# A change to a kernel

A Trainium2 kernel in raw Bass. Each change is traced through the code before it is run; then its result is given, and at the end why.

## The inputs

From the reference program:

~~~python
D_MODEL = 1024
BATCH = 1
SEQ = 512
DEPTH = 1
GRID_W = 64
CTX_LEN = 256
DN_HEADS = 4
DN_DK = 128
DN_DV = 128
DN_QK = DN_HEADS * DN_DK
DN_WIDTH = DN_HEADS * DN_DV
DN_CONV_DIM = 2 * DN_QK + DN_WIDTH
SHORT_CONV = 7
CHUNK = 64
CF_CH = 512
CF_K = 31
D_MIX = DN_WIDTH + CF_CH
OFF_Z = DN_CONV_DIM
OFF_BA = OFF_Z + DN_WIDTH
OFF_CF = OFF_BA + 4 * DN_HEADS
D_IN = OFF_CF + 2 * CF_CH
N_EXPERTS = 64
TOP_K = 6
N_GROUPS = 8
TOPK_GROUPS = 4
D_EXPERT = 256
D_SHARED = 256
ROUTED_SCALE = 2.5
MOE_BLOCK = 128
EPS = 1e-6
SSM_GROUP = 16
SSM_WIDTH = D_MODEL // 2
SSM_GROUPS = SSM_WIDTH // SSM_GROUP
SSM_STATE = 64
CONV_WIDTH = D_MODEL
CONV_K = 3
D_FF = 4 * D_MODEL
NORM_EPS = 1e-6
DT_MIN = 1e-3
DT_MAX = 1e-1
SPLIT_SIZES = (SSM_WIDTH, CONV_WIDTH, CONV_WIDTH, CONV_WIDTH, D_MODEL, D_MODEL)
IN_COLS = sum(SPLIT_SIZES)
SPLIT_POINTS = tuple(int(v) for v in np.cumsum(SPLIT_SIZES)[:-1])
_drawn_inputs = setup_inputs
def setup_inputs(seed=0):
    out = dict(first_inputs(seed))
    for name, value in second_inputs(seed + 1).items():
        if name != "x":
            out[name + "_2"] = value
    return out
def setup_inputs(seed=0):
    import zlib
    import numpy as np
    out = dict(_drawn_inputs(seed))
    spreads = {}
    factors = {'c_ctx': 3.91,
     'cf_ln_g': 2.912,
     'cf_ln_b': 3.62,
     'norm_mix_g_2': 3.038,
     'b_in_2': 3.031,
     'lam_re_2': 64.0,
     'lam_im_2': 38.272,
     'log_dt_2': 39.616,
     'ssm_b_re_2': 54.24,
     'ssm_b_im_2': 54.4,
     'ssm_c_re_2': 54.728,
     'ssm_c_im_2': 53.432,
     'conv_b_2': 24.565,
     'norm_mlp_g_2': 12.962,
     'norm_final_g_2': 8.083,
     'ssm_d_2': 8.0}
    for name, (base, spread) in spreads.items():
        noise = np.random.default_rng([zlib.crc32(name.encode()), seed]).standard_normal(out[name].shape)
        drawn = base * np.exp(spread * noise) if base else spread * noise
        out[name] = jnp.asarray(drawn.astype(out[name].dtype))
    for name, factor in factors.items():
        out[name] = (out[name] * factor).astype(out[name].dtype)
    return out
~~~

## The kernel

This version passes the check below. Parts that the changes do not touch are left out, as marked.

~~~python
import concourse.bass as bass
from concourse import mybir
from contextlib import ExitStack
F32 = mybir.dt.float32
U32 = mybir.dt.uint32
I32 = mybir.dt.int32
ALU = mybir.AluOpType
ACT = mybir.ActivationFunctionType
AX = mybir.AxisListType
P = 128
D = 1024
KD = D // P
T_X, T_C = 512, 256
# ... lines 14 to 18 left out
BLK = HEADS * CHUNK
# ... lines 20 to 27 left out
N_EXP, TOP_K, N_GRP, GRP, KEEP_GRP = 64, 6, 8, 8, 4
# ... lines 29 to 57 left out
def build(nc, a, out, h2d, yd):
    ctx = ExitStack()
    with ctx:
# ... lines 61 to 63 left out
        def S(name):
            if name not in sems:
                sems[name] = nc.alloc_semaphore(f"{PHASES[phase[0]]}_{name}")
            return sems[name]
        top = [0]
        def at(off, n):
            assert off + n <= 53184, (off, n)
            top[0] = max(top[0], off + n)
            return arena[:, off:off + n]
        bank = [ctx.enter_context(nc.psum_tensor(f"bank{i}", [P, 512], F32)) for i in range(8)]
# ... lines 74 to 83 left out
        o += 12 * LC
        XR_AT = o
        x_raw = at(o, NT * D).rearrange("p (t d) -> p t d", t=NT)
        kn = at(o, NT * HP).rearrange("p (t c) -> p t c", t=NT)
        vt = at(o + NT * HP, NT * HP).rearrange("p (t c) -> p t c", t=NT)
        qn = at(o + 2 * NT * HP, NT_X * HP).rearrange("p (t c) -> p t c", t=NT_X)
        o += 2 * NT * HP + NT_X * HP
        modrow = at(o, 4 * D).rearrange("p (r d) -> p r d", r=4)
        o += 4 * D
        SZ_AT = o
        sz = at(o, 4 * 512).rearrange("p (h t) -> p h t", h=4)
        o += 4 * 512
        yc = at(o, 4 * 512).rearrange("p (h t) -> p h t", h=4)
        o += 4 * 512
        cols = at(o, N_COLS)
        o += N_COLS
        ident = at(o, P); o += P
        ones = at(o, P); o += P
        upto = at(o, 2 * P).rearrange("p (d c) -> p d c", d=2); o += 2 * P
        lvlc = at(o, 2 * 6 * CHUNK).rearrange("p (d l c) -> p d l c", d=2, l=6)
        pair = at(o + 768, 4 * CHUNK).rearrange("p (d w c) -> p d w c", d=2, w=2)
        negm = at(o + 1024, 2 * CHUNK).rearrange("p (d c) -> p d c", d=2)
        gcs_all = at(o + 1152, 48).rearrange("p (d t h) -> p d t h", d=2, t=NT)
        glx = at(o + 1200, 96).rearrange("p (c t d h) -> p c t d h", c=2, t=NT, d=2)
        eg_all = at(o + 1296, 48).rearrange("p (d t h) -> p d t h", d=2, t=NT)
        bge = at(o + 1344, 48).rearrange("p (d t h) -> p d t h", d=2, t=NT)
        swap = at(o + 1392, P)
# ... lines 111 to 117 stand in the diff
        TE = [TB + 512 * i for i in range(11)]
        def blocks(*offs):
            return [at(off, 512) for off in offs]
        cbqd = blocks(TE[8], TE[9])
        ett1 = blocks(TE[2], TE[3])
        mm_ = blocks(TE[4], TE[5])
        kbg = blocks(TE[0], TE[1])
        itlt = [blocks(R2[0], R2[1]), blocks(TA[7], TA[8])]
        xy = [blocks(R2[2], R2[3]), blocks(TA[9], TE[10])]
        vb = [blocks(R2[4], R2[5]), blocks(TE[6], TE[7])]
        kd = [blocks(R2[6], R2[7]), blocks(TA[0], TA[1])]
        wT = blocks(TA[2], TA[3])
        qdT = [blocks(TA[4], TA[5]), blocks(TA[10], TA[11])]
        vn = at(TA[6], 512)
        def h4(ap):
            return ap.rearrange("p (h c) -> p h c", h=HEADS)
        def hw(ap):
            return ap.rearrange("p (h w c) -> p h w c", h=HEADS, w=2)
        def rows64(c):
            return slice(CHUNK * c, CHUNK * c + CHUNK)
        def hd(h):
            return slice(h * P, (h + 1) * P)
        def hc(h, base=0):
            return slice(base + h * CHUNK, base + (h + 1) * CHUNK)
        def chunk_of(l, j):
            return j if l == 0 else 1 - j
        def col(name, i=0, n=1):
            s, _ = COLS[name]
            return cols[:, s + i:s + i + n]
# ... lines 147 to 153 stand in the diff
        mc = take(32).rearrange("p (i s) -> p i s", s=2)
        scg = take(16).rearrange("p (k s) -> p k s", s=2)
        ba = take(NT * 16).rearrange("p (t d w h) -> p t d w h", t=NT, d=2, w=2)
        bg = take(NT * 16).rearrange("p (t d w h) -> p t d w h", t=NT, d=2, w=2)
        beta, gg = bg[:, :, :, 0, :], bg[:, :, :, 1, :]
        g1 = take(NT * 8).rearrange("p (t d h) -> p t d h", t=NT, d=2)
        g2 = take(NT * 8).rearrange("p (t d h) -> p t d h", t=NT, d=2)
        nal = take(8)
        ssq = take(8)
        rq = take(8)
        rq2 = take(8)
        so = take(16); so2 = take(16); so3 = take(16)
        rowb = take(16)
        eps1, epsP, one1 = take(1), take(1), take(1)
        sq_cf = at(WCH + 2048, 2048).rearrange("p (j t) -> p j t", j=4)
        cv = ring[1][:, 0:2048].rearrange("p (j t) -> p j t", j=4)
        o = RING * WCH + KD * (T_C + T_X) + 12 * LC
        xr = at(o, NT_X * D).rearrange("p (t d) -> p t d", t=NT_X)
        heads = at(o + 4096, KD * T_X).rearrange("p (k t) -> p k t", k=KD)
        h2 = at(o + 12288, NT_X * D).rearrange("p (t d) -> p t d", t=NT_X)
        h2T = at(o + 4096, KD * T_X).rearrange("p (k t) -> p k t", k=KD)
        sq4 = at(TB, 2048)
        cen = ring[1][:, 0:2048].rearrange("p (j t) -> p j t", j=4)
        wo1 = at(RING * WCH + KD * (T_C + T_X), WCH).rearrange("p (k c) -> p k c", k=KD)
        rst = at(2 * WCH, 512)
        gtmp = [at(2 * WCH + 512 + 512 * i, 512) for i in range(2)]
        gffn = at(2 * WCH + 2048, D)
        cols2 = at(TB, N_COLS2)
        o = TB + N_COLS2
        def col2(name, i=0, n=1):
            b, _ = COLS2[name]
            return cols2[:, b + i:b + i + n]
        padb = [at(TB + 784 * i, LC + 2 * PAD) for i in range(2)]
        acc = [at(TB + 1568 + 784 * i, LC) for i in range(2)]
        csp = at(TB + 3648, KD * 32).rearrange("p (k c) -> p k c", k=KD)
        parts = [at(TB + 3904 + 512 * i, 512) for i in range(2)]
        wbap = acc[0][:, 0:KD * 32].rearrange("p (k c) -> p k c", k=KD)
        ba_part = acc[1][:, 0:T_C + T_X]
        pick16 = at(TB + 1568 + 784 + T_C + T_X, 16)
        rslot = [at(SZ_AT, WCH), at(XR_AT, WCH)]
        sq_t = [at(TB + 512 * i, 512) for i in range(2)]
        sg_t = at(TB + 3136, 512)
        junk = [at(tmpA + D * i, D) for i in range(2)]
        tokT = slice(T_C, T_C + T_X)
        tokX = slice(PAD + T_C, PAD + T_C + T_X)
        def bc(ap, shape):
            return ap.to_broadcast(shape)
        LOADS = [("wmod", j) for j in range(4)] + [("win", j) for j in range(6)] + [("wout", 0), ("wout", 1)]
        SLOTS = [0, 1, 2, 0, 1, 2, 0, 1, 2, 0, 0, 1]
        NTH = [SLOTS[:n + 1].count(SLOTS[n]) for n in range(12)]
# ... lines 204 to 209 stand in the diff
            s = t * P if t < NT_C else PAD + t * P
            return slice(s, s + P)
        def end_phase():
            nc.all_engine_barrier()
            nc.clear_and_free_semaphores(list(sems.values()))
            nc.all_engine_barrier()
            sems.clear()
            phase[0] += 1
        with nc.Block() as block:
            @block.sync
            def _(sp):
                sp.dma_start(cs, a["cT"]).then_inc(S("c_in"), 16)
                sp.dma_start(cols, a["cols"]).then_inc(S("cols_in"), 16)
                def spent(n):
                    if n < 4:
                        return S("modcol_mm"), n + 1
                    if n < 7:
                        return S("qkv_mm"), 4 * (n - 3)
                    return S("zcf_mm"), 4 * (n - 6)
                def wload(n):
                    before = [m for m in range(n) if SLOTS[m] == SLOTS[n]]
                    if before:
                        sp.wait_ge(*spent(before[-1]))
                    name, j = LOADS[n]
                    sp.dma_start(ring[SLOTS[n]], a[name][j]).then_inc(S(f"w_in{SLOTS[n]}"), 16)
                def rload(r):
                    if r == 1:
                        sp.wait_ge(S("tp_mm"), 2 * KD)
# ... lines 238 to 243 stand in the diff
                sp.dma_start(x_raw[:, 0:NT_C, :], a["ctx"].rearrange("(t p) d -> p t d", p=P)).then_inc(S("ctx_in"), 16)
                wload(2)
                wload(3)
# ... lines 247 to 253 stand in the diff
                    rload(r)
# ... lines 255 to 260 stand in the diff
                    sp.wait_ge(S(f"gram{l}"), 6)
                sp.dma_start(wo1.rearrange("p k c -> p (k c)"), a["wout"][1]).then_inc(S("wo1_in"), 16)
                for l in range(2):
                    sp.wait_ge(S(f"kd{l}"), 6)
                    sp.wait_ge(S(f"kbg{l}"), 6)
                    sp.wait_ge(S(f"vb{l}"), 6)
                sp.dma_start(xr, a["x"].rearrange("(t p) d -> p t d", p=P)).then_inc(S("xr_in"), 16)
                sp.wait_ge(S("ws_mm"), 10)
                sp.dma_start(gffn, a["rows"][ROWS["g_ffn"][0]:ROWS["g_ffn"][0] + D].partition_broadcast(P)).then_inc(S("gffn_in"), 16)
            @block.tensor
            def _(pe):
                def arrived(n):
                    pe.wait_ge(S(f"w_in{SLOTS[n]}"), 16 * NTH[n])
                    return ring[SLOTS[n]].rearrange("p (k c) -> p k c", k=KD)
                def quarters(b, w):
                    for step in range(2):
                        for j in range(4):
                            k = 2 * j + step
                            mm = pe.matmul(b[32 * j:32 * j + 32, :], csp[:, k, :], w[:, k, :], start=(step == 0), stop=(step == 1))
                    return mm
                pe.wait_ge(S("cs"), 1)
                for n in range(4):
                    w = arrived(n)
                    if n >= 2:
                        pe.wait_ge(S("part"), n - 1)
                    quarters(bank[5 + n % 2], w).then_inc(S("modcol_mm"), 1)
                    pe.wait_ge(S("part"), n + 1)
                    if n == 0:
# ... lines 289 to 291 left out
                    for m in range(4):
                        mm = pe.transpose(bank[7][:, m * P:(m + 1) * P], parts[n % 2][:, m * P:(m + 1) * P], ident)
# ... lines 294 to 300 left out
                    if u == 1:
                        pe.wait_ge(S("xn"), NT)
                    if u >= 4:
                        pe.wait_ge(S(("hT_x", "hT_c")[u % 2]), u // 2 - 1)
                    for j, t in enumerate(tiles):
                        mm = pe.transpose(bank[1 + u % 4][:, j * P:(j + 1) * P], x_raw[:, t, k * P:(k + 1) * P], ident)
                    mm.then_inc(S("tp_mm"), 1)
                pe.wait_ge(S("hT_x"), KD)
                pe.wait_ge(S("hT_c"), KD)
                pe.wait_ge(S("wbap"), 1)
                for step in range(2):
                    for j in range(4):
                        k = 2 * j + step
                        pe.matmul(bank[5][32 * j:32 * j + 32, :], wbap[:, k, :], hT[:, k, T_C:], start=(step == 0), stop=(step == 1))
                for step in range(2):
                    for j in range(4):
                        k = 2 * j + step
                        mm = pe.matmul(bank[6][32 * j:32 * j + 32, 0:T_C], wbap[:, k, :], hT[:, k, 0:T_C], start=(step == 0), stop=(step == 1))
                mm.then_inc(S("bap_mm"), 1)
                def heads_in():
                    pe.wait_ge(S("ba_part"), 2)
                    pe.wait_ge(S("pick16"), 1)
                    for t in range(NT):
                        mm = pe.matmul(bank[0][:, t * 16:(t + 1) * 16], ba_part[:, t * P:(t + 1) * P], pick16, start=True, stop=True)
                    mm.then_inc(S("ba_mm"), 1)
                def modrow_part(r):
                    pe.wait_ge(S(f"r_in{r % 2}"), 16 * (r // 2 + 1))
# ... lines 328 to 338 stand in the diff
                    bx, bcx = bank[1 + 2 * (m % 2)], bank[2 + 2 * (m % 2)]
                    if m >= 2:
                        pe.wait_ge(S("qkv_cp"), m - 1)
                    for k in range(KD):
                        lhs = w[:, k, (m % 4) * P:(m % 4 + 1) * P]
                        mm = pe.matmul(bx[:, 0:T_X], lhs, hT[:, k, T_C:], start=(k == 0), stop=(k == KD - 1))
                        if m >= 4:
                            mm = pe.matmul(bcx[:, 0:T_C], lhs, hT[:, k, 0:T_C], start=(k == 0), stop=(k == KD - 1))
# ... lines 347 to 365 stand in the diff
                        pe.wait_ge(S("yc"), (g - 7) // 2 + 1)
                    for k in range(KD):
                        mm = pe.matmul(b[:, :], w[:, k, (g % 4) * P:(g % 4 + 1) * P], hT[:, k, T_C:],
                                       start=(k == 0), stop=(k == KD - 1))
                    mm.then_inc(S("zcf_mm"), 1)
                def tokens(t):
                    for w3 in range(3):
                        if w3 == 0 and t < NT_C:
                            continue
                        pe.wait_ge(S("qkv_silu"), 4 * (w3 + 1))
                        if t == 0 and w3 == 1:
                            pe.wait_ge(S("qkv_cp"), 12)
                        if t >= 1:
                            pe.wait_ge(S("kqn"), t)
                            pe.wait_ge(S("vt"), t)
                        for h in range(HEADS):
                            mm = pe.transpose(bank[w3][:, h * P:(h + 1) * P], qkvT[:, 4 * w3 + h, tok(t)], ident)
                    mm.then_inc(S("tm_mm"), 1)
                def normed(t):
                    if t >= 1:
                        pe.wait_ge(S("kqT"), t)
                    pe.wait_ge(S("kqn"), t + 1)
                    for h in range(HEADS):
                        mm = pe.transpose(bank[3][:, h * P:(h + 1) * P], kn[:, t, h * P:(h + 1) * P], ident)
                    if t == NT_C:
                        pe.wait_ge(S("gcs"), 1)
                    if t >= NT_C:
# ... lines 393 to 598 left out
                for k in range(4, KD):
                    pe.wait_ge(S("cfh"), k - 3)
                    for t in range(NT_X):
                        pe.matmul(bank[t][:, :], heads[:, k, t * P:(t + 1) * P], w[:, k, :], start=(k == 4), stop=False)
                pe.wait_ge(S("onr"), 1)
                pe.wait_ge(S("cmask"), 1)
                for h in range(HEADS):
                    for a in range(4):
                        lo, hi = min(MIX[a]), max(MIX[a])
                        view = bank[4 + h][:, :].rearrange("p (b c) -> p b c", c=CHUNK)[:, lo:hi + 1:hi - lo, :]
                        mm = pe.matmul(view, o_acc[:, a, hd(h)], ident if MIX[a][0] == lo else swap, start=True, stop=True)
                    mm.then_inc(S("hd_mm"), 1)
                for t in range(NT_X):
                    for k in range(4):
                        if t == 0:
                            pe.wait_ge(S("hd"), k + 1)
                        mm = pe.matmul(bank[t][:, :], heads[:, k, t * P:(t + 1) * P], w[:, k, :], start=False, stop=(k == 3))
                    mm.then_inc(S("wo_mm"), 1)
                pe.wait_ge(S("wo1_in"), 16)
                for t in range(NT_X):
                    for k in range(KD):
                        mm = pe.matmul(bank[4 + t][:, :], heads[:, k, t * P:(t + 1) * P], wo1[:, k, :], start=(k == 0), stop=(k == KD - 1))
                    mm.then_inc(S("wo_mm"), 1)
            @block.scalar
            def _(act):
                act.wait_ge(S("c_in"), 16)
                act.wait_ge(S("csp0"), 1)
# ... lines 626 to 632 stand in the diff
                        act.wait_ge(S("ss"), t - NT_C - 1 if t >= NT_C else t + 3)
                    act.activation(junk[t % 2], x_raw[:, t, :], ACT.Square, accum_out=ss[:, t:t + 1]).then_inc(S("ss"), 1)
                def col_part(n):
                    act.wait_ge(S("modcol_mm"), n + 1)
                    if n >= 2:
                        act.wait_ge(S("modcol_tp"), n - 1)
                    part(n, bank[5 + n % 2])
                col_part(0)
                act.wait_ge(S("x_in"), 16)
                for t in range(NT_C, NT):
                    square(t)
                act.wait_ge(S("ss"), NT_X)
                act.wait_ge(S("consts"), 1)
                act.activation(rt[:, NT_C:NT], ss[:, NT_C:NT], ACT.Sqrt, scale=1.0 / D, bias=eps1).then_inc(S("rt"), 1)
                col_part(1)
                act.wait_ge(S("ctx_in"), 16)
                for t in range(NT_C):
                    square(t)
                act.wait_ge(S("ss"), NT)
                act.activation(rt[:, 0:NT_C], ss[:, 0:NT_C], ACT.Sqrt, scale=1.0 / D, bias=eps1).then_inc(S("rt"), 1)
                col_part(2)
                col_part(3)
                act.wait_ge(S("scg"), 1)
                for k in range(KD):
                    act.wait_ge(S("tp_mm"), 2 * k + 1)
                    act.activation(hT[:, k, T_C:], bank[1 + 2 * k % 4][:, :], ACT.Identity, scale=scg[:, k, 0:1],
                                   bias=mc[:, k, 0:1]).then_inc(S("hT_x"), 1)
                act.wait_ge(S("padz"), 2)
                for m in range(13):
# ... lines 662 to 676 left out
                    if 1 <= m <= 8:
                        act.wait_ge(S("modrow_mm"), m)
                        part(3 + m, bank[5 + (m - 1) % 2])
# ... lines 680 to 819 left out
            def _(dve):
                count = {}
                def link(ins, signal="dve_chain"):
                    count[signal] = count.get(signal, 0) + 1
                    ins.then_inc(S(signal), 1)
                    dve.wait_ge(S(signal), count[signal])
# ... lines 826 to 829 left out
                def modcol(n):
                    dve.wait_ge(S("modcol_tp"), n + 1)
                    v = bank[7][:, :].rearrange("p (m j r) -> p m r j", m=4, j=4)
                    dve.tensor_reduce(mc[:, 4 * n:4 * n + 4, :], v[:, :, 0:2, :], AX.X, ALU.add).then_inc(S("modcol_rd"), 1)
# ... lines 834 to 838 left out
                dve.tensor_reduce(pick16, ident.rearrange("p (j c) -> p c j", j=4)[:, 0:16, :], AX.X, ALU.add).then_inc(S("pick16"), 1)
# ... lines 840 to 866 left out
                    dve.memset(padb[i][:, 0:PAD], 0.0)
                    dve.memset(padb[i][:, PAD + T_C:2 * PAD + T_C], 0.0)
                    dve.memset(padb[i][:, 2 * PAD + T_C + T_X:], 0.0).then_inc(S("padz"), 1)
                mid = CF_K // 2
                def conv_step(j, off):
                    if off == 0:
                        if j == 0:
                            dve.wait_ge(S("zcf_mm"), 4)
                        dve.wait_ge(S("yc"), j + 1)
                        dve.tensor_scalar(cv[:, j, :], yc[:, j, :], col("cf_w", j * CF_K + mid), col("cf_b", j), ALU.mult, ALU.add).then_inc(S("cv_a"), 1)
                        return
                    n = (CF_ROWS - off) * CF_W
                    dve.wait_ge(S("cv_a"), 15 * j + 2 * off - 1)
                    dve.scalar_tensor_tensor(out=cv[:, j, 0:n], in0=yc[:, j, off * CF_W:], scalar=col("cf_w", j * CF_K + mid + off),
                                             in1=cv[:, j, 0:n], op0=ALU.mult, op1=ALU.add).then_inc(S("cv_a"), 1)
                    dve.wait_ge(S("cv_a"), 15 * j + 2 * off)
                    dve.scalar_tensor_tensor(out=cv[:, j, off * CF_W:], in0=yc[:, j, 0:n], scalar=col("cf_w", j * CF_K + mid - off),
                                             in1=cv[:, j, off * CF_W:], op0=ALU.mult, op1=ALU.add).then_inc(S("cv_a"), 1)
                steps = iter([(j, off) for j in range(4) for off in range(CF_ROWS)])
                def head_gates():
                    dve.wait_ge(S("ba_mm"), 1)
                    link(dve.tensor_copy(ba.rearrange("p t d w h -> p (t d w h)"), bank[0][:, 0:NT * 16]), "ba")
                    dve.wait_ge(S("row_in"), 16)
                    db = rowb[:, 8:16].rearrange("p (o d h) -> p o d h", o=1, d=2)
                    for t in range(NT):
                        ins = dve.tensor_tensor(g1[:, t, :, :], ba[:, t, :, 1, :], db[:, 0, :, :], ALU.add)
                    link(ins)
# ... lines 894 to 904 stand in the diff
                    pd, ac = padb[m % 2], acc[m % 2]
                    lo, n = (tokX.start, T_X) if m < 4 else (0, LC)
                    ac = ac[:, lo:lo + n]
                    link(dve.tensor_scalar(ac, pd[:, lo:lo + n], col("conv_w", m * CONV_K), None, ALU.mult))
                    for i in range(1, CONV_K):
                        ins = dve.scalar_tensor_tensor(out=ac, in0=pd[:, lo + i:lo + i + n], scalar=col("conv_w", m * CONV_K + i),
                                                       in1=ac, op0=ALU.mult, op1=ALU.add)
# ... lines 912 to 922 stand in the diff
                dve.wait_ge(S("g_b"), 3)
                link(dve.tensor_tensor(g1, g1, g2, ALU.add))
                na = nal.rearrange("p (o d h) -> p o d h", o=1, d=2)
                for t in range(NT):
                    ins = dve.scalar_tensor_tensor(out=gg[:, t, :, :], in0=g1[:, t, :, :], scalar=-1.0, in1=na[:, 0, :, :],
                                                   op0=ALU.mult, op1=ALU.mult)
                ins.then_inc(S("gg"), 1)
                nsq = 0
                for t in range(NT):
                    nsq += 1
                    dve.wait_ge(S("sq"), nsq)
                    dve.tensor_reduce(ssq[:, 0:4], h4(sq_t[0]), AX.X, ALU.add)
                    if t >= NT_C:
                        nsq += 1
                        dve.wait_ge(S("sq"), nsq)
                        dve.tensor_reduce(ssq[:, 4:8], h4(sq_t[1]), AX.X, ALU.add).then_inc(S("ssq"), 1)
                    else:
                        dve.memset(ssq[:, 4:8], 1.0).then_inc(S("ssq"), 1)
                    dve.wait_ge(S("rq"), 2 * (t + 1))
                    link(dve.reciprocal(rq2, rq))
                    r3 = rq2.rearrange("p (a h o) -> p a h o", a=2, o=1)
                    ins = dve.tensor_tensor(h4(kn[:, t, :]), h4(bank[1][:, :]), bc(r3[:, 0, :, :], [P, 4, P]), ALU.mult)
                    if t >= NT_C:
                        ins = dve.tensor_tensor(h4(qn[:, t - NT_C, :]), h4(bank[0][:, :]), bc(r3[:, 1, :, :], [P, 4, P]), ALU.mult)
                    ins.then_inc(S("kqn"), 1)
                    if t == NT_C - 1:
                        dve.wait_ge(S("gcs_mm"), 2)
# ... lines 950 to 1003 left out
                def update(l, p, n):
# ... lines 1005 to 1008 left out
                    part = slice(0, 2 * BLK) if n < 4 else slice(BLK, 2 * BLK)
                    B = xy[p % 2][l][:, part]
                    dve.tensor_tensor(B, B, bank[1 + 2 * l][:, part], ALU.subtract).then_inc(S(f"y{l}"), 1)
# ... lines 1012 to 1032 left out
                    for l in range(2):
                        update(l, p, 0)
                    conv()
                    if p >= 1:
                        carry(p - 1, 1)
                        if p == 5:
                            out_add(p - 1, 1)
                    for l in range(2):
                        update(l, p, 1)
                    if p == 0:
                        gated(3)
                    conv()
                    for n in range(2, 5):
                        for l in range(2):
                            update(l, p, n)
                        conv()
                dve.wait_ge(S("cf_sum"), 1)
                for j in range(4):
                    dve.scalar_tensor_tensor(out=cen[:, j, :], in0=bank[7][:, :], scalar=-1.0 / 512, in1=cv[:, j, :],
                                             op0=ALU.mult, op1=ALU.add).then_inc(S("cen"), 1)
                carry(5, 0)
                out_add(5, 0)
                dve.wait_ge(S("cf_rt"), 1)
                link(dve.reciprocal(rst, rst))
                dve.wait_ge(S("cen"), 4)
                dve.wait_ge(S("cf_sq"), 4)
                for j in range(4):
# ... lines 1060 to 1065 stand in the diff
                dve.wait_ge(S("orq"), 1)
                link(dve.reciprocal(so2, so))
                o16 = o_acc.rearrange("p t (h c) -> p (t h) c", c=P)
                dve.tensor_tensor(o16, o16, bc(so2.rearrange("p (g o) -> p g o", o=1), [P, 16, P]), ALU.mult).then_inc(S("onr"), 1)
                link(dve.tensor_tensor(modrow[:, 2, :], modrow[:, 2, :], gffn, ALU.mult))
                for h in range(HEADS):
                    dve.wait_ge(S("hd_mm"), h + 1)
                    dve.scalar_tensor_tensor(out=heads[:, h, :], in0=bank[4 + h][:, :], scalar=col("dn_norm_g"), in1=sz[:, h, :],
                                             op0=ALU.mult, op1=ALU.mult).then_inc(S("hd"), 1)
                dve.wait_ge(S("xr_in"), 16)
                def settled(n):
                    half, t = n // 4, n % 4
                    dve.wait_ge(S("wo_mm"), n + 1)
                    cs_ = slice(512 * half, 512 * half + 512)
                    if n >= 2:
                        dve.wait_ge(S("xmid"), n - 1)
                    link(dve.tensor_tensor(gtmp[n % 2], bank[n][:, :], modrow[:, 0, cs_], ALU.mult))
                    dve.tensor_tensor(xr[:, t, cs_], xr[:, t, cs_], gtmp[n % 2], ALU.add).then_inc(S("xmid"), 1)
                def ffn_norm(t):
                    dve.wait_ge(S("hrt"), t + 1)
                    link(dve.reciprocal(rs[:, t:t + 1], rt[:, t:t + 1]))
                    link(dve.scalar_tensor_tensor(out=h2[:, t, :], in0=xr[:, t, :], scalar=rs[:, t:t + 1], in1=modrow[:, 2, :],
                                                  op0=ALU.mult, op1=ALU.mult))
                    dve.tensor_tensor(h2[:, t, :], h2[:, t, :], modrow[:, 1, :], ALU.add).then_inc(S("h2"), 1)
                for n in range(8):
                    settled(n)
                    if n >= 5:
                        ffn_norm(n - 5)
                ffn_norm(3)
            @block.gpsimd
            def _(pool):
                pool.memset(ident, 0.0)
                pool.memset(ones, 1.0)
                pool.memset(upto.rearrange("p d c -> p (d c)"), 1.0)
                pool.memset(lvl.rearrange("p d l c -> p (d l c)"), 1.0).then_inc(S("ident"), 1)
# ... lines 1101 to 1111 stand in the diff
                                       channel_multiplier=cm).then_inc(S("mk"), 1)
                    nm[0] += 1
                    pool.wait_ge(S("mk"), nm[0])
                for d in range(2):
                    sgn = 1 if d == 0 else -1
                    m = upto[:, d, :]
                    keep(m, ALU.is_ge, 0, [[sgn, P]], -sgn)
                    v = m.rearrange("p (b c) -> p b c", c=CHUNK)
                    keep(v, ALU.is_ge, 0, [[-CHUNK, 2], [0, CHUNK]], 1)
                    keep(v, ALU.is_ge, CHUNK - 1, [[CHUNK, 2], [0, CHUNK]], -1)
                    pool.sem_inc(S("masks"), 1)
                    for l, s in enumerate([1] + LEVELS):
                        m = lvl[:, d, l, :]
                        nb = P // (2 * s)
                        v = m.rearrange("p (b u c) -> p b u c", u=2, c=s)
                        lo, hi = (0, s - 1) if d == 0 else (s, 2 * s - 1)
                        keep(v, ALU.is_ge, -lo, [[-2 * s, nb], [0, 2], [0, s]], 1)
                        keep(v, ALU.is_ge, hi, [[2 * s, nb], [0, 2], [0, s]], -1)
                        if d == 0:
                            keep(v, ALU.is_ge, -1, [[0, nb], [1, 2], [0, s]], 0)
                        else:
                            keep(v, ALU.is_ge, 0, [[0, nb], [-1, 2], [0, s]], 0)
                        pool.sem_inc(S("masks"), 1)
                for d in range(2):
                    for c in range(2):
                        r = rows64(c)
                        pool.tensor_copy(lvlc[r, d, :, :], lvl[r, d, :, rows64(c)])
# ... lines 1139 to 1151 left out
                    for w in range(2):
                        v = h4(cbqd[l][:, w * BLK:(w + 1) * BLK])
                        ins = pool.tensor_tensor(v, bc(pair[:, d, w:w + 1, :], [P, 4, CHUNK]),
                                                 bc(bg[:, t, d, w, :].rearrange("p (h o) -> p h o", o=1), [P, 4, CHUNK]), ALU.mult)
                    ins.then_inc(S(f"cb{l}"), 1)
                def queries(l, p):
                    d, t = PAIRS[p][l]
                    pool.wait_ge(S(f"grow{l}"), p + 1)
                    pool.wait_ge(S("eg"), 1)
                    e3 = bc(eg_all[:, d, t, :].rearrange("p (h o) -> p h o", o=1), [P, 4, P])
                    pool.tensor_tensor(h4(cbqd[l]), h4(qn[:, t - NT_C, :]), e3, ALU.mult).then_inc(S(f"qd{l}"), 1)
                def keys(l, p):
                    d, t = PAIRS[p][l]
                    last = CHUNK - 1 if d == 0 else 0
                    pool.wait_ge(S(f"ex{l}"), p + 1)
                    if p >= 2:
                        pool.wait_ge(S("su_mm"), 2 * p - 2)
                    pool.tensor_tensor(h4(kd[p % 2][l]), h4(kn[:, t, :]), bc(hw(mm_[l])[:, :, 0, last:last + 1], [P, 4, P]),
                                       ALU.mult).then_inc(S(f"kd{l}"), 1)
                def level(l, p, n):
                    d, t = PAIRS[p][l]
                    pool.wait_ge(S(f"lt{l}"), p + 1)
                    if n == 1:
                        pool.wait_ge(S(f"kd{l}"), p + 1)
                    if n >= 2:
                        pool.wait_ge(S(f"t1_mm{l}"), 5 * p + n - 1)
                    pool.tensor_tensor(hw(mm_[l])[:, :, 1 - n % 2, :], hw(itlt[p % 2][l])[:, :, 1, :],
# ... lines 1179 to 1185 stand in the diff
                    if p >= 2:
                        for l in range(2):
                            queries(l, p)
                    for l in range(2):
                        level(l, p, 0)
                    for l in range(2):
                        keys(l, p)
                    for n in range(1, 5):
                        for l in range(2):
                            level(l, p, n)
                            if n == 3 and p < 5:
                                chunks(l, p + 1)
        end_phase()
        GROUP = 3
        G_MIN, G_MAX = 22, 47
        NCOL = GROUP * (G_MAX + 1)
        GUW = KD * 2 * F_EXP
        HALF = P // 2
        slot = [at(EXPW * i, EXPW) for i in range(GROUP)]
        w_sh = at(RING * WCH + KD * (T_C + T_X), EXPW)
        xg = [at(24576 + D * i, D) for i in range(2)]
        PL = 24576 + 2 * D
        MB = TB + N_COLS2
        xgT = [at(MB + D * i, D).rearrange("p (k c) -> p k c", k=KD) for i in range(2)]
        sgl = at(42020, 1024).rearrange("p (m c) -> p m c", m=2)
        hs = at(43044, 1024).rearrange("p (m c) -> p m c", m=2)
        posx = at(MB + 2048, 4 * NCOL).rearrange("p (t n) -> p t n", t=NT_X)
# ... lines 1213 to 1264 left out
        def load_moe(sp):
            sp.dma_start(cols2, a["cols2"]).then_inc(S("cols2_in"), 16)
            sp.dma_start(w_sh, a["wsh"]).then_inc(S("wsh_in"), 16)
            sp.dma_start(rbias, a["rows"][16:16 + N_EXP].partition_broadcast(P)).then_inc(S("rb_in"), 16)
# ... lines 1269 to 1306 left out
            sp.dma_start(gfin, a["rows"][ROWS["g_final"][0]:ROWS["g_final"][0] + D].partition_broadcast(P)).then_inc(S("gfin_in"), 16)
# ... lines 1308 to 1313 left out
            for t in range(NT_X):
# ... lines 1315 to 1319 left out
                rows_t = yd[t * P * TOP_K:(t + 1) * P * TOP_K, :].rearrange("(p k) d -> p (k d)", k=TOP_K)
# ... lines 1321 to 1564 left out
        def moe_dve(dve):
            count = {}
            def link(ins, signal="dve_route"):
                count[signal] = count.get(signal, 0) + 1
                ins.then_inc(S(signal), 1)
                dve.wait_ge(S(signal), count[signal])
# ... lines 1571 to 1575 left out
            dve.tensor_reduce(ixsum, ident.rearrange("p (t c) -> p c t", t=4)[:, 0:8, :], AX.X, ALU.add)
# ... lines 1577 to 1588 left out
            def choose(val, m8, k, seg, gt, eq, cnt, cum, n):
# ... lines 1590 to 1592 left out
                dve.tensor_reduce(cnt, v4(gt), AX.X, ALU.add)
# ... lines 1594 to 1623 left out
            dve.tensor_reduce(rsm[10][:, 0:4], v4(ra[10]), AX.X, ALU.add)
# ... lines 1625 to 1639 left out
            dve.tensor_tensor(wd, wd, bc(modrow[:, 3, :].rearrange("p (o c) -> p o c", o=1), [P, 2, D]), ALU.mult).then_inc(S("wdg"), 1)
# ... lines 1641 to 1663 left out
            dve.tensor_reduce(rank, tmp, AX.X, ALU.add)
            link(dve.tensor_tensor(excl, ov, less, ALU.mult))
            link(dve.tensor_reduce(exc, excl, AX.X, ALU.add))
# ... lines 1667 to 1669 left out
            link(dve.tensor_reduce(grp, tmp, AX.X, ALU.add))
# ... lines 1671 to 1673 left out
            link(dve.tensor_reduce(rsm[13][:, 8:9], rsm[13][:, 0:8], AX.X, ALU.add))
# ... lines 1675 to 1683 left out
            part = ra[4][:, 0:NCOL]
            link(dve.tensor_scalar(col_item, col_item, -1.0, None, ALU.add))
            dve.tensor_scalar(offT, col_item, exc, 1.0, ALU.subtract, ALU.add)
            link(dve.tensor_scalar(part, col_item, exc, None, ALU.is_ge))
            link(dve.scalar_tensor_tensor(out=part, in0=col_item, scalar=inc_, in1=part, op0=ALU.is_lt, op1=ALU.mult))
            dve.scalar_tensor_tensor(out=offT, in0=offT, scalar=128.0, in1=part, op0=ALU.mult, op1=ALU.mult)
            link(dve.tensor_tensor(selT[:, 0:NCOL], selT[:, 0:NCOL], part, ALU.add))
# ... lines 1691 to 1734 left out
            def out(n, h, i):
                w(dve, "dn_mm", n + 1)
                w(dve, "settled", n + 1)
                dve.scalar_tensor_tensor(out=yb[h][:, 0:512], in0=bank[5][:, :], scalar=wsl[h], in1=modrow[:, 3, 0:512], op0=ALU.mult,
                                         op1=ALU.mult).then_inc(S("y"), 1)
                dve.scalar_tensor_tensor(out=yb[h][:, 512:1024], in0=bank[6][:, :], scalar=wsl[h], in1=modrow[:, 3, 512:1024], op0=ALU.mult,
# ... lines 1741 to 1803 left out
        def moe_pool(pool):
# ... lines 1805 to 1821 left out
            def scatter(n, h):
# ... lines 1823 to 1825 left out
                pool.indirect_dma_start(yd, bass.IndirectOffsetOnAxis(ap=sidx[h], axis=0), yb[h], None,
# ... lines 1827 to 1886 left out
        def tk(n):
            hs_at[0] += n
            assert hs_at[0] <= 2432
# ... lines 1890 to 1934 left out
        with nc.Block() as block:
            @block.sync
            def _(sp):
# ... lines 1938 to 1956 left out
                for n in range(1, len(CHUNKS2)):
# ... lines 1958 to 1965 left out
                    if kind == "t" and j == 1:
                        r1 = ROWS["g_final2"][0]
                        sp.dma_start(growf, a["rows"][r1:r1 + D].partition_broadcast(P)).then_inc(S("gf2_in"), 16)
# ... lines 1969 to 2346 left out
                def link(ins, signal="dve_link"):
                    count[signal] = count.get(signal, 0) + 1
                    ins.then_inc(S(signal), 1)
                    dve.wait_ge(S(signal), count[signal])
# ... lines 2351 to 2756 left out
def _layout(g):
# ... lines 2758 to 2761 left out
    a["b_mod_row"] = g["b_mod"][0][2 * D:]
# ... lines 2763 to 2809 left out
def kernel(**inputs):
# ... lines 2811 to 2819 left out
    yd = nc.dram_tensor("expert_rows", (T_X * TOP_K, D), F32, kind="Internal").ap()
    build(nc, aps, out, h2d, yd)
    r = run_bass_kernel_spmd(nc, [{f"in_{name}": v for name, v in arrays.items()}], core_ids=[0])
    return r.results[0]["out"].reshape(1, T_X, D)
~~~

## The check

Each version is built for the chip and then run in the instruction-level simulator with its race detector on. The run must end, and the outputs must be finite and agree with the reference within bounds. A version can fail by a data race, a semaphore race, a deadlock, NaN or inf, wrong values, a read of memory that it has not written, or a refusal by the build. The simulator fills memory that was never written with NaN and refuses most reads of bytes that still belong to an earlier tile.

## Change 1, to the kernel above

~~~diff
--- before.py
+++ after.py
@@ -111,7 +111,9 @@
         o += 12 * P
         lvl = at(3 * WCH + KD * (T_C + T_X) + 10 * LC, 2 * 6 * P).rearrange("p (d l c) -> p d l c", d=2, l=6)
         small = at(o, 640); o += 640
-        pick = at(o, P); o += P
+        mr4 = at(o, P).rearrange("p (j c) -> p j c", j=4); o += P
+        mrs = small[:, 576:608]
+        mrb = small[:, 608:640]
         TB = o
         R2 = [2 * WCH + 512 * i for i in range(8)]
         TA = [tmpA + 512 * i for i in range(12)]
@@ -147,7 +149,7 @@
         sm = [0]
         def take(n):
             sm[0] += n
-            assert sm[0] <= 640
+            assert sm[0] <= 576
             return small[:, sm[0] - n:sm[0]]
         cs = take(16).rearrange("p (k s) -> p k s", k=KD)
         ss, rt, rs = take(NT), take(NT), take(NT)
@@ -204,6 +206,8 @@
         n_w = 12
         PAIRS = [((0, p), (1, [1, 0, 5, 4, 3, 2][p])) for p in range(6)]
         MIX = [(0, 7), (6, 1), (2, 5), (4, 3)]
+        mr_parts = yd[0:16, :].rearrange("(j r) d -> j (r d)", j=4)
+        mr_row = yd[16:20, :].rearrange("r d -> (r d)")
         def mix_of(p, j):
             return 2 * (p - 2) + j if p < 4 else (3 - j if p == 4 else 1 - j)
         def tok(t):
@@ -238,6 +242,9 @@
                     if r >= 2:
                         sp.wait_ge(S("modrow_mm"), r - 1)
                     sp.dma_start(rslot[r % 2], a["wmod"][4 + r]).then_inc(S(f"r_in{r % 2}"), 16)
+                def rstore(r):
+                    sp.wait_ge(S("part"), 4 + r + 1)
+                    sp.dma_start(mr_parts[:, r * 512:(r + 1) * 512], parts[r % 2][0:97:32, :]).then_inc(S("mr_out"), 16)
                 wload(0)
                 sp.dma_start(x_raw[:, NT_C:NT, :], a["x"].rearrange("(t p) d -> p t d", p=P)).then_inc(S("x_in"), 16)
                 wload(1)
@@ -247,7 +254,7 @@
                 sp.dma_start(rowb, a["rows"][0:16].partition_broadcast(P)).then_inc(S("row_in"), 16)
                 wload(4)
                 wload(5)
-                sp.dma_start(modrow.rearrange("p r d -> p (r d)"), a["b_mod_row"].partition_broadcast(P)).then_inc(S("mb_in"), 16)
+                sp.dma_start(mrb, a["b_mod_row"].rearrange("(p c) -> p c", c=32)).then_inc(S("mb_in"), 16)
                 rload(0)
                 wload(6)
                 for r in range(1, 4):
@@ -255,6 +262,15 @@
                 wload(7)
                 for r in range(4, 8):
                     rload(r)
+                    rstore(r - 4)
+                for r in range(4, 8):
+                    rstore(r)
+                sp.wait_ge(S("mr_out"), 16 * 8)
+                sp.dma_start(mr4, mr_parts.rearrange("j (p c) -> p j c", c=32)).then_inc(S("mr4_in"), 16)
+                sp.wait_ge(S("mr_sum"), 1)
+                sp.dma_start(mr_row.rearrange("(p c) -> p c", c=32), mrs).then_inc(S("mrs_out"), 16)
+                sp.wait_ge(S("mrs_out"), 16)
+                sp.dma_start(modrow.rearrange("p r d -> p (r d)"), mr_row.partition_broadcast(P)).then_inc(S("modrow_in"), 16)
                 for n in range(8, n_w - 1):
                     wload(n)
                 for l in range(2):
@@ -328,11 +344,6 @@
                     if r >= 2:
                         pe.wait_ge(S("part"), 4 + r - 1)
                     quarters(bank[5 + r % 2], rslot[r % 2].rearrange("p (k c) -> p k c", k=KD)).then_inc(S("modrow_mm"), 1)
-                def modrow_sum(r):
-                    pe.wait_ge(S("part"), 4 + r + 1)
-                    if r >= 1:
-                        pe.wait_ge(S("modrow"), r)
-                    pe.matmul(bank[7][:, :], pick, parts[r % 2], start=True, stop=True).then_inc(S("modsum_mm"), 1)
                 for m in range(12):
                     if m % 4 == 0:
                         w = arrived(4 + m // 4)
@@ -347,19 +358,13 @@
                     mm.then_inc(S("qkv_mm"), 1)
                     if m == 0:
                         heads_in()
-                    if m == 1:
-                        pe.wait_ge(S("pick"), 4)
                     if 1 <= m <= 8:
                         modrow_part(m - 1)
-                    if 2 <= m <= 9:
-                        modrow_sum(m - 2)
                 def gate_block(g):
                     w = arrived(7 + g // 4)
                     b = bank[5 + g % 3]
                     if g == 0:
                         pe.wait_ge(S("part"), 12)
-                    if g == 2:
-                        pe.wait_ge(S("modrow"), 8)
                     if 3 <= g < 7:
                         pe.wait_ge(S("z"), g - 2)
                     if g >= 7:
@@ -626,7 +631,7 @@
                 act.activation(csp[:, :, 0:2], cs, ACT.Silu).then_inc(S("cs"), 1)
                 def part(n, b):
                     if n >= 6:
-                        act.wait_ge(S("modsum_mm"), n - 5)
+                        act.wait_ge(S("mr_out"), 16 * (n - 5))
                     act.activation(parts[n % 2], b[:, :], ACT.Copy).then_inc(S("part"), 1)
                 def square(t):
                     if t >= NT_C + 2 or t < NT_C:
@@ -894,11 +899,9 @@
                     link(dve.tensor_scalar(g2, g1, 0.0, 2.0, ALU.max, ALU.mult))
                     link(dve.tensor_tensor(g2, g1, g2, ALU.subtract))
                     link(dve.tensor_scalar(g1, g1, 0.0, None, ALU.max), "g_a")
-                mr = modrow.rearrange("p r d -> p (r d)")
                 for m in range(12):
                     if m == 1:
                         head_gates()
-                        dve.wait_ge(S("mb_in"), 16)
                     dve.wait_ge(S("qkv_cp"), m + 1)
                     if m >= 2:
                         dve.wait_ge(S("qkv_silu"), m - 1)
@@ -912,11 +915,11 @@
                         if i < CONV_K - 1:
                             link(ins)
                     ins.then_inc(S("conv"), 1)
-                    if 2 <= m <= 9:
-                        r = m - 2
-                        dve.wait_ge(S("modsum_mm"), r + 1)
-                        dve.tensor_tensor(mr[:, r * 512:(r + 1) * 512], bank[7][:, :], mr[:, r * 512:(r + 1) * 512],
-                                          ALU.add).then_inc(S("modrow"), 1)
+                    if m == 10:
+                        dve.wait_ge(S("mr4_in"), 16)
+                        dve.wait_ge(S("mb_in"), 16)
+                        link(dve.tensor_reduce(mrs, mr4.rearrange("p j c -> p c j"), AX.X, ALU.add))
+                        dve.tensor_tensor(mrs, mrs, mrb, ALU.add).then_inc(S("mr_sum"), 1)
                 def gated(j):
                     dve.wait_ge(S("cfs"), j + 1)
                     dve.tensor_tensor(yc[:, j, :], bank[5 + (4 + 2 * j) % 3][:, :], sg_t, ALU.mult).then_inc(S("yc"), 1)
@@ -1060,6 +1063,7 @@
                     dve.tensor_tensor(cen[:, j, :], cen[:, j, :], rst, ALU.mult).then_inc(S("cfn"), 1)
                 out_add(5, 1)
                 dve.wait_ge(S("gffn_in"), 16)
+                dve.wait_ge(S("modrow_in"), 16)
                 link(dve.tensor_scalar(modrow[:, 2, :], modrow[:, 2, :], 1.0, None, ALU.add))
                 dve.wait_ge(S("osq"), 1)
                 dve.tensor_reduce(so, sq4.rearrange("p (g c) -> p g c", c=P), AX.X, ALU.add).then_inc(S("ossq"), 1)
@@ -1101,11 +1105,6 @@
                 pool.wait_ge(S("ident"), 1)
                 pool.affine_select(out=ident, in_=ident, compare_op=ALU.not_equal, fill=1.0, base=0, pattern=[[-1, P]],
                                    channel_multiplier=1).then_inc(S("ident"), 1)
-                pool.memset(pick, 0.0).then_inc(S("pick0"), 1)
-                pool.wait_ge(S("pick0"), 1)
-                for j in range(4):
-                    pool.memset(pick[32 * j:32 * j + 1, :], 1.0).then_inc(S("pick"), 1)
-                    pool.wait_ge(S("pick"), j + 1)
                 nm = [0]
                 def keep(ap, op, base, pattern, cm):
                     pool.affine_select(out=ap, in_=ap, compare_op=op, fill=0.0, base=base, pattern=pattern,
@@ -1179,7 +1178,7 @@
                                        bc(lvlc[:, d, n + 1:n + 2, :], [P, 4, CHUNK]), ALU.mult).then_inc(S(f"ctm{l}"), 1)
                 pool.wait_ge(S("gg"), 1)
                 pool.wait_ge(S("beta"), 1)
-                pool.wait_ge(S("modsum_mm"), 8)
+                pool.wait_ge(S("mr_out"), 16 * 8)
                 for l in range(2):
                     chunks(l, 0)
                 for p in range(6):
~~~

### Trace

1. Hunks in order.
- Layout: `pick` [P,128] becomes `mr4` [P,4,32]; `mrs` and `mrb` take `small[:, 576:608]` and `small[:, 608:640]`.
- `take` limit drops from 640 to 576.
- `mr_parts` is `yd[0:16]` as [4,4096]; `mr_row` is `yd[16:20]` flat, 4096.
- SP: adds `rstore(r)` on `mr_out`; the bias load goes to `mrb` (`mb_in`); a round trip follows over `mr4_in`, `mr_sum`, `mrs_out`, `modrow_in`.
- PE: drops `modrow_sum`, the `pick` wait and the `modrow` wait at g == 2 (bank 7).
- ACT: `part(n)` for n >= 6 waits `mr_out` at `16 * (n - 5)` instead of `modsum_mm`.
- DVE: per-r adds become one reduce and add at m == 10; `modrow_in` is waited for before `modrow[:, 2, :]`.
- Pool: drops the `pick` fills; waits `mr_out` 128 instead of `modsum_mm` 8.

2. Does `small` still fit? Visible takes with NT = 6: 16+18+32+16+96+96+48+48 = 370, then 8+8+8+8 = 402, 48 for so/so2/so3 = 450, 16 for `rowb` = 466, 3 constants = 469. That is below 576, so `mrs` and `mrb` are not overlapped by any printed take.

3. Is the arithmetic the same? `pick` had ones on partitions 0, 32, 64, 96, so the old matmul summed those four rows of `parts` onto all partitions. `parts[r % 2][0:97:32, :]` names the same four rows, [4,512]. The destination is `mr_parts[:, r*512:(r+1)*512]`, [4,512]. For r = 7 it covers 3584:4096, the end of the row. Then `mr4[p,j,c]` = part j at element 32p+c, with 128*32 = 4096. The reduce over j gives [P,32], `mrb` has the same layout, and `mr_row` gets element 32p+c. The broadcast load fills [P,4096]. The numbers agree.

4. Are the operands legal? The partition step of 32 sits in dim 0 of a DMA operand. The Trainium skill's rule that dim 0 steps exactly one row is for compute engines; for DMA it says the partition comes from dim 0, and that holds here. The DVE operands are fp32 SBUF tiles, all starting on partition 0. Nothing illegal shows.

5. Are the DRAM reads ordered after the writes? `sp.wait_ge(S("mr_out"), 16 * 8)` is the full total of eight stores, so only full completion meets it before `mr4` is loaded. `mrs_out` 16 is a single DMA waited for before the `modrow` load. Later users of `yd` run after `end_phase()`, and DVE waits `modrow_in` before then. These are ordered.

6. Can the queues block each other? SP runs rload(4) (needs `modrow_mm` 3), rstore(0) (needs `part` 5), rload(5) (`modrow_mm` 4), rstore(1) (`part` 6), rload(6) (`modrow_mm` 5), rstore(2) (`part` 7), rload(7), rstore(3), then rstore(4) to rstore(7).
- `modrow_mm` 5 is r = 4: it needs `part` 7, thus part(6), thus `mr_out` 16, and rstore(0) is already issued.
- `modrow_mm` 6 is r = 5: it needs `part` 8, thus part(7), thus `mr_out` 32, and rstore(1) is already issued.
- The last, part(11), needs `mr_out` 96: rstore(5) waits `part` 10, which part(9) gives.

DVE at m == 10 needs `mr4_in`. That follows `part` 12, whose last part sits at ACT m = 8. PE q/k/v blocks use loads 4 to 6, all issued earlier; wload(8) is later, but only g >= 4 needs it. No cycle in the printed lines.

7. Who frees bank 7 now? The dropped waits protected the DVE reads of the row sums, which no longer exist. The earlier bank 7 read, `modcol`, comes before `scg`, on which ACT's `hT` rests, and PE waits `hT_x` before this loop. Bank 7 is free at g == 2.

8. What does ACT's new wait protect? part(6) overwrites `parts[0]`, which rstore(0) reads; part(7) overwrites `parts[1]`, which rstore(1) reads. Both stores raise the one semaphore `mr_out`. Can rstore(1) be in flight while rstore(0) is unfinished?
- rstore(0) is issued once `part` >= 5, that is, after part(4).
- Between them SP executes rload(5), which waits `modrow_mm` 4. This is r = 3, needing `part` 6 and its own rows. It needs nothing from `mr_out`.
- rstore(1) waits `part` >= 6, given by part(5). part(5) has n = 5, so `if n >= 6` skips the `mr_out` wait.

So no line puts completion of rstore(0) before the issue of rstore(1).

9. Could queue order save it? Both stores are issued from SP. The Trainium skill's DMA page says completion is not FIFO per issuing engine. It also says that each participating engine posts its own +1, so two DMAs in flight on one semaphore can fill each other's count. With outer dim 4, k is at most 4: the sequencer writes at least 12 at once for each store. Store 0 gives 12; store 1 gives another 12, total 24. `mr_out` >= 16 is thus met with neither store's data moved. ACT may then rewrite `parts[0]` under store 0's read.

10. A middle trip: part(8) waits 48 with stores 0, 1, 2 counted. rstore(3) needs `part` 8, from part(7), which needs only `mr_out` 32, so store 3 can also be in flight and its increments can help reach 48 while store 2 reads `parts[0]`. The last trip, part(11), waits 96 while store 6, issued after `part` 11, can contribute. The fault repeats in every later trip.

11. The contrast inside the code: `r_in{r % 2}` and `w_in{SLOTS[n]}` have one semaphore per slot, whereas `mr_out` has one for both slots. Pool's `16 * 8` is a full total and safe; the partial waits in `part` are not.

12. Forecast: values, space, operand rules and waits for progress hold on the printed lines. The first fault is ACT's `act.wait_ge(S("mr_out"), 16 * (n - 5))` at n = 6, a threshold that increments of two unordered stores can meet. Its consequence is an unordered overwrite of `parts[0]`, but the wait itself is the defect, so a semaphore race is expected ahead of a plain data race report.

Verdict before the run: it fails with a semaphore race (chance of passing: 13 in 100).

### Result

The version failed with a semaphore race.

~~~text
SemaphoreRace: SP (I-85) increments semaphore 116:mixer_mr_out from 16 to 32 and is not ordered after Activation (I-3594)'s wait for it >= 16, which can be met by SP (I-81) (incremented it to 16) and also by this update: on hardware the wait may pass after either.
~~~

## Trying a fix

Step 8 found this: I-81 is `rstore(0)`, raising `mr_out` to 16, I-85 is `rstore(1)`, raising it to 32, and Activation's I-3594 is the wait at n = 6. Each half of `parts` needs its own semaphore; the full-total waits must then cover both.

~~~diff
--- before.py
+++ after.py
@@ -245,5 +245,5 @@
                 def rstore(r):
                     sp.wait_ge(S("part"), 4 + r + 1)
-                    sp.dma_start(mr_parts[:, r * 512:(r + 1) * 512], parts[r % 2][0:97:32, :]).then_inc(S("mr_out"), 16)
+                    sp.dma_start(mr_parts[:, r * 512:(r + 1) * 512], parts[r % 2][0:97:32, :]).then_inc(S(f"mr_out{r % 2}"), 16)
                 wload(0)
                 sp.dma_start(x_raw[:, NT_C:NT, :], a["x"].rearrange("(t p) d -> p t d", p=P)).then_inc(S("x_in"), 16)
@@ -266,5 +266,6 @@
                 for r in range(4, 8):
                     rstore(r)
-                sp.wait_ge(S("mr_out"), 16 * 8)
+                for i in range(2):
+                    sp.wait_ge(S(f"mr_out{i}"), 16 * 4)
                 sp.dma_start(mr4, mr_parts.rearrange("j (p c) -> p j c", c=32)).then_inc(S("mr4_in"), 16)
                 sp.wait_ge(S("mr_sum"), 1)
@@ -632,5 +633,5 @@
                 def part(n, b):
                     if n >= 6:
-                        act.wait_ge(S("mr_out"), 16 * (n - 5))
+                        act.wait_ge(S(f"mr_out{n % 2}"), 16 * ((n - 4) // 2))
                     act.activation(parts[n % 2], b[:, :], ACT.Copy).then_inc(S("part"), 1)
                 def square(t):
@@ -1179,5 +1180,6 @@
                 pool.wait_ge(S("gg"), 1)
                 pool.wait_ge(S("beta"), 1)
-                pool.wait_ge(S("mr_out"), 16 * 8)
+                for i in range(2):
+                    pool.wait_ge(S(f"mr_out{i}"), 16 * 4)
                 for l in range(2):
                     chunks(l, 0)
~~~

For n = 6 to 11 the thresholds become 16, 16, 32, 32, 48, 48, each counting exactly the stores of that half up to number n - 6. The next store of the half waits for `part` n + 1, so its increment follows ACT's wait. Both totals end at 64. The issue order is unchanged, so no new cycle appears. One more semaphore is taken; the remaining risk is a second fault in the DRAM round trip or in left-out users of the reused regions. Chance of passing: 84 in 100.

The patched version passed the check.

The run confirms that the check passes with both halves split. The version was not run on a chip, and no run tested one wait alone. The patch cures the fault: each store that a wait of its own half does not count now comes after that wait. It costs one semaphore and gives up neither the overlap of stores on different halves nor any part of the change. The printed lines show no other place to mend.

## Why change 1 failed

An increment that a wait for at least a count did not count is safe when it is ordered after the wait, or after the increments that the wait counted. The second store had neither order: `if n >= 6` lets part(5) through without a wait. The Trainium skill's DMA page gives the mechanism.

By the page's account, on a chip `parts[0]` may be overwritten while rstore(0) still reads it (not run). The original kernel waited on `modsum_mm` there, raised by PE matmuls, which complete in program order.

The trace in hindsight. The forecast was right. Step 8 decided it. Step 9 added the arithmetic, 12 + 12 = 24, which is past 16; that is a hardware count from the skill page, not run. Step 10's trips recount correctly: 48 for part(8), 96 for part(11).

Step 7 rests partly on left-out lines, since not all the code between `modcol` and `scg` is printed, and step 6 covers printed lines only. The patched version's pass settles, for the simulator, the space, layout, deadlock and bank 7 doubts of steps 2, 3, 6 and 7. The overwrite of `parts[0]` in step 9 follows from the same wait, and the patched version does not allow it.

To carry over. When a double-buffered source is drained by DMAs and the reuse wait changes to their completion semaphore, check whether the next slot's DMA is ordered after that wait, or after the completion of the DMAs that the wait counts. If it is ordered after neither, a partial count on one shared semaphore does not name which DMA finished.
